# A change to a kernel

A Trainium2 kernel in raw Bass. Each change is traced through the code before it is run; then its result is given, and at the end why.

## The inputs

From the reference program:

~~~python
D_MODEL = 1024
BATCH = 1
SEQ = 2048
DEPTH = 1
DEC_BATCH = 8
DEC_SEQ = 8
PAST_LEN = 8192
PAGE_SIZE = 128
HEAD_DIM = 64
H_A = 8
Q_LORA = 384
KV_LORA = 256
QK_NOPE = 64
QK_ROPE = 32
V_HEAD = 64
H_B = 4
DILATED_PATTERNS = ((128, 1), (512, 4), (2048, 16))
WIN_MAX = 2048
ROT_DIM = HEAD_DIM // 4
H_C = 4
N_MEM = 256
MIX_A = H_A * V_HEAD
MIX_B = H_B * HEAD_DIM
MIX_C = H_C * HEAD_DIM
MIX_WIDTH = MIX_A + MIX_B + MIX_C
ROPE_THETA = 500000.0
EPS = 1e-6
Q_BLOCK = 128
ATT_SCALE = HEAD_DIM ** -0.5
MLA_SCALE = (QK_NOPE + QK_ROPE) ** -0.5
PROJ_SIZES = (Q_LORA, KV_LORA, QK_ROPE, MIX_B, MIX_B, MIX_B, MIX_C, MIX_WIDTH)
D_PROJ = sum(PROJ_SIZES)
SPLIT_POINTS = tuple(int(c) for c in np.cumsum(PROJ_SIZES)[:-1])
kernel_name = 'hymba_mla_dilated_memxattn_decode_step'
_drawn_inputs = setup_inputs
def setup_inputs(seed: int = 0) -> dict:
    key = jax.random.key(seed)
    ks = jax.random.split(key, 21)
    n_pages = PAST_LEN // PAGE_SIZE
    n_used = DEC_BATCH * n_pages
    n_pool = n_used + n_used // 4
    buf_len = min(WIN_MAX, PAST_LEN)
    def normal(k, shape, scale=1.0):
        return jax.random.normal(k, shape, jnp.float32) * scale
    def gain(k, n):
        return 1.0 + normal(k, (DEPTH, n), 0.01)
    page_table = jax.random.permutation(ks[5], n_pool)[:n_used].reshape(DEC_BATCH, n_pages).astype(jnp.int32)
    return {
        'x_prompt': normal(ks[0], (BATCH, SEQ, D_MODEL)),
        'x_sample': normal(ks[1], (DEC_BATCH, DEC_SEQ, D_MODEL)),
        'mem_prompt': normal(ks[2], (BATCH, N_MEM, D_MODEL)),
        'cache_ckv': normal(ks[3], (DEPTH, n_pool, PAGE_SIZE, KV_LORA)),
        'cache_krope': normal(ks[4], (DEPTH, n_pool, PAGE_SIZE, QK_ROPE)),
        'page_table': page_table,
        'cache_win_k': normal(ks[6], (DEPTH, DEC_BATCH, buf_len, H_B, HEAD_DIM)),
        'cache_win_v': normal(ks[7], (DEPTH, DEC_BATCH, buf_len, H_B, HEAD_DIM)),
        'cache_mem_k': normal(ks[8], (DEPTH, DEC_BATCH, N_MEM, H_C, HEAD_DIM)),
        'cache_mem_v': normal(ks[9], (DEPTH, DEC_BATCH, N_MEM, H_C, HEAD_DIM)),
        'norm_in': gain(ks[10], D_MODEL),
        'w_in': normal(ks[11], (DEPTH, D_MODEL, D_PROJ), D_MODEL ** -0.5),
        'q_a_norm': gain(ks[12], Q_LORA),
        'w_uq': normal(ks[13], (DEPTH, Q_LORA, H_A, QK_NOPE + QK_ROPE), Q_LORA ** -0.5),
        'kv_a_norm': gain(ks[14], KV_LORA),
        'w_uk': normal(ks[15], (DEPTH, KV_LORA, H_A, QK_NOPE), KV_LORA ** -0.5),
        'w_uv': normal(ks[16], (DEPTH, KV_LORA, H_A, V_HEAD), KV_LORA ** -0.5),
        'mem_norm': gain(ks[17], D_MODEL),
        'w_mem_kv': normal(ks[18], (DEPTH, D_MODEL, 2 * MIX_C), D_MODEL ** -0.5),
        'w_out': normal(ks[19], (DEPTH, MIX_WIDTH, D_MODEL), MIX_WIDTH ** -0.5),
        'norm_final': 1.0 + normal(ks[20], (D_MODEL,), 0.01),
    }
def setup_inputs(seed=0):
    import zlib
    import numpy as np
    out = dict(_drawn_inputs(seed))
    spreads = {}
    factors = {'cache_ckv': 7.248,
     'cache_krope': 8.0,
     'norm_in': 5.728,
     'q_a_norm': 8.0,
     'kv_a_norm': 5.792,
     'mem_norm': 5.769,
     'norm_final': 5.872}
    for name, (base, spread) in spreads.items():
        noise = np.random.default_rng([zlib.crc32(name.encode()), seed]).standard_normal(out[name].shape)
        drawn = base * np.exp(spread * noise) if base else spread * noise
        out[name] = jnp.asarray(drawn.astype(out[name].dtype))
    for name, factor in factors.items():
        out[name] = (out[name] * factor).astype(out[name].dtype)
    return out
~~~

## The kernel

This version passes the check below. Parts that the changes do not touch are left out, as marked.

~~~python
from contextlib import ExitStack
import numpy as np
import concourse.bass as bass
from concourse import mybir
F32 = mybir.dt.float32
F32R = mybir.dt.float32r
I32 = mybir.dt.int32
ALU = mybir.AluOpType
ACT = mybir.ActivationFunctionType
AXX = mybir.AxisListType.X
P = 128
D = 1024
DK = D // P
SEQ = 2048
NT_PROMPT = SEQ // P
DEC_B, DEC_T = 8, 8
NS = DEC_B * DEC_T
NT = NT_PROMPT + 1
TOK = NT * P
H_A, NOPE, ROPE, VH = 8, 64, 32, 64
QL, KVL = 384, 256
H_B, H_C, HD = 4, 4, 64
# ... lines 23 to 25 left out
PAGE, N_PAGES, PAST = 128, 64, 8192
# ... lines 27 to 34 left out
NC = len(CHUNKS)
# ... lines 36 to 56 left out
def memory_keys_values(nc, io, mkT, mv):
    with ExitStack() as stack:
        b = Buffers(nc, stack, "mem")
        MT = NMEM // P
# ... lines 61 to 67 left out
        acc = b.ps("acc", [P, MT, 512])
# ... lines 69 to 86 left out
        def _(act):
# ... lines 88 to 93 left out
            for t in range(MT):
                act.wait_ge(proj_done, t + 1)
                act.activation(kv[:, t, :], acc[:, t, :], ACT.Copy, scale=r[:, t:t + 1]).then_inc(kv_done, 1)
# ... lines 97 to 99 left out
        def _(dve):
# ... lines 101 to 106 left out
            dve.reciprocal(r[:], sq[:]).then_inc(r_done, 1)
# ... lines 108 to 122 left out
def input_projection(nc, io, in_rms):
    with ExitStack() as stack:
# ... lines 125 to 141 left out
        ckv = b.sb("ckv", [P, 2, KVL])
# ... lines 143 to 150 left out
        acc = b.ps("acc", [P, NC, 512])
# ... lines 152 to 166 left out
        def _(sp):
            sp.dma_start(gain[:], io["in_gain"]).then_inc(consts, 16)
            sp.dma_start(ident[:], io["ident"]).then_inc(consts, 16)
            sp.dma_start(kv_gain[:], io["kv_gain"].rearrange("(o n) -> o n", o=1).broadcast_to([P, KVL])).then_inc(consts, 16)
            sp.dma_start(q_gain[:], io["q_gain"].rearrange("(o n) -> o n", o=1).broadcast_to([P, QL])).then_inc(consts, 16)
            def load(n, k, u):
                sp.wait_ge(x_low, n + 1)
                sp.wait_ge(rope_done, n + 1)
                sp.dma_start(x_raw[:, u, :, :], io["xT"].rearrange("(k p) t -> p k t", p=P)[:, :, bass.ds(n * P, P)]).then_inc(x_loaded[u], 16)
                sp.dma_start(rot[:, u, :], io["rot"][bass.ds(n * P, P), :]).then_inc(x_loaded[u], 16)
                sp.wait_ge(rows_used, n + 1)
                sp.dma_start(rows[:, u, :], io["x"][bass.ds(n * P, P), :]).then_inc(rows_loaded[u], 16)
# ... lines 179 to 189 left out
        def _(pool):
            def store(n, u):
# ... lines 192 to 194 left out
                pool.dma_start(io["ckv_out"][t, :], ckv[:, u, :]).then_inc(stored, 16)
# ... lines 196 to 218 left out
        def _(act):
# ... lines 220 to 226 left out
            def tile(n, k, u, last=False):
# ... lines 228 to 232 left out
                act.activation(junk[:, QL:], acc[:, 1, 0:KVL], ACT.Square, accum_out=ss[:, u, 2:3]).then_inc(stats_done, 1)
# ... lines 234 to 242 left out
                act.activation(kr_in[:, u, :], acc[:, 0, QL:QL + ROPE], ACT.Copy, scale=r[:, u, 0:1]).then_inc(act_evac, 1)
                act.wait_ge(dve_evac, n * 2 + 4)
                act.activation(qkb[:, u, 0:H_B, :], acc[:, 1, KVL:].rearrange("p (h d) -> p h d", d=HD), ACT.Copy, scale=r[:, u, 0:1]).then_inc(act_evac, 1)
                act.wait_ge(proj_done, n * NC + 2 * NC + 3)
                act.activation(qkb[:, u, H_B:, :], acc[:, 2, 0:256].rearrange("p (h d) -> p h d", d=HD), ACT.Copy, scale=r[:, u, 0:1])
                act.activation(vb[:, u, :], acc[:, 2, 256:512], ACT.Copy, scale=r[:, u, 0:1]).then_inc(act_evac, 1)
                act.wait_ge(proj_done, n * NC + 2 * NC + 4)
                act.activation(qc[:, u, :], acc[:, 3, 0:256], ACT.Copy, scale=r[:, u, 0:1]).then_inc(act_evac, 1)
# ... lines 251 to 259 left out
        def _(dve):
# ... lines 261 to 267 left out
            def tile(n, u, last=False):
                links = [0]
                def link(ins):
                    links[0] += 1
                    ins.then_inc(chain, 1)
# ... lines 273 to 284 left out
                dve.tensor_copy(in_rms[:, bass.ds(n, 1)], r[:, u, 0:1]).then_inc(r_done, 1)
                dve.wait_ge(staging_free, n + 1)
                dve.scalar_tensor_tensor(cq[:, u, :], acc[:, 0, 0:QL], r[:, u, 1:2], q_gain[:], ALU.mult, ALU.mult).then_inc(dve_evac, 1)
                dve.scalar_tensor_tensor(ckv[:, u, :], acc[:, 1, 0:KVL], r[:, u, 2:3], kv_gain[:], ALU.mult, ALU.mult).then_inc(dve_evac, 1)
# ... lines 289 to 291 left out
                for j, (a, t) in enumerate(((x1, c16), (x2, s16), (x2, c16), (x1, s16))):
                    ins = dve.tensor_tensor(rt[:, j, :], a, t, ALU.mult)
# ... lines 294 to 300 left out
                for j, (a, t) in enumerate(((y1, c8), (y2, s8), (y2, c8), (y1, s8))):
                    ins = dve.tensor_tensor(bt[:, j, :, :], a, t, ALU.mult)
# ... lines 303 to 371 left out
def prompt_windows_and_memory(nc, io, mkT, mv):
    REC = 256 + 2 * H_B
    NBUF = 4
    with ExitStack() as stack:
# ... lines 376 to 385 left out
        probs = b.sb("probs", [P, 2, H_B, 2 * P])
# ... lines 387 to 394 left out
        total = b.sb("total", [P, H_B])
# ... lines 396 to 399 left out
        outs = b.ps("outs", [P, 2, 512])
# ... lines 401 to 406 left out
        top_done, copied, scaled_sums, total_done, inverted, shares, weighted_done, pair_added, mem_inverted = (
            b.sem(n) for n in ("top_done", "copied", "scaled_sums", "total_done", "inverted", "shares",
# ... lines 409 to 418 left out
        def run(eng, slot, drain):
# ... lines 420 to 441 left out
        def _(sp):
# ... lines 443 to 448 left out
            def slot(w, i, q, s, seg, stages, first):
# ... lines 450 to 466 left out
                if 3 in stages:
# ... lines 468 to 474 left out
                    else:
                        c0 = MIX_A if seg == "d1" else MIX_A + 256
                        sp.dma_start(io["mix"][bass.ds(v * P, P), c0:c0 + 256], out[:, u, :]).then_inc(stored[u], 16)
# ... lines 478 to 562 left out
        def _(dve):
            dve.wait_ge(loaded, 64)
            dve.wait_ge(zeroed, 1)
            def link(ins, done, v):
                ins.then_inc(done, 1)
                dve.wait_ge(done, v + 1)
            def slot(w, i, q, s, seg, stages, first):
                base = s * NT_PROMPT
                if 0 in stages:
                    n, u = blocks_of(seg, q, first), q % 2
                    dve.wait_ge(scores_done, base + w + 1)
                    if not (s == 0 and first and q < 2):
                        dve.wait_ge(turned_done, base + w - 1)
                    if not (s == 0 and first):
# ... lines 577 to 579 left out
                    for h in range(H_B):
                        m = dve.tensor_tensor_reduce(probs[:, u, h, (2 - n) * P:], scores[:, u, h % 2, h // 2, (2 - n) * P:],
# ... lines 582 to 592 left out
                if 2 in stages:
# ... lines 594 to 596 left out
                    if seg in ("d16", "d4"):
                        dve.tensor_copy(rec[:, qv, 0, 0:256], outs[:, u, 0:256]).then_inc(result_done, 1)
                    elif seg == "d1":
                        dve.wait_ge(part_done, v + 1)
                        link(dve.tensor_copy(rec[:, qv, 0, 0:256], outs[:, u, 0:256]), copied, v)
                        link(dve.tensor_tensor(sums[:], part[:, qv, :, :], rec[:, qv, :, 256 + H_B:], ALU.mult), scaled_sums, v)
                        link(dve.tensor_reduce(total[:], sums[:].rearrange("p g h -> p h g"), AXX, ALU.add), total_done, v)
                        link(dve.reciprocal(total[:], total[:]), inverted, v)
                        link(dve.tensor_tensor(part[:, qv, :, :], part[:, qv, :, :],
                                               total[:].rearrange("p (o h) -> p o h", o=1).broadcast_to([P, 3, H_B]), ALU.mult), shares, v)
                        for g in range(3):
                            ins = dve.tensor_tensor(weighted[:, g, :].rearrange("p (h d) -> p h d", d=HD),
                                                    rec[:, qv, g, 0:256].rearrange("p (h d) -> p h d", d=HD),
                                                    part[:, qv, g, :].rearrange("p (h o) -> p h o", o=1).broadcast_to([P, H_B, HD]), ALU.mult)
                        link(ins, weighted_done, v)
                        link(dve.tensor_tensor(added[:], weighted[:, 0, :], weighted[:, 1, :], ALU.add), pair_added, v)
                        dve.tensor_tensor(out[:, qv, :], added[:], weighted[:, 2, :], ALU.add).then_inc(result_done, 1)
                    else:
                        link(dve.reciprocal(total[:], rec[:, qv, 0, 256 + H_B:]), mem_inverted, v)
                        dve.tensor_tensor(out[:, qv, :].rearrange("p (h d) -> p h d", d=HD),
                                          outs[:, u, 0:256].rearrange("p (h d) -> p h d", d=HD),
                                          total[:].rearrange("p (h o) -> p h o", o=1).broadcast_to([P, H_B, HD]), ALU.mult).then_inc(result_done, 1)
                if 1 in stages:
                    v, qv = w - 1, (q - 1) % NBUF
                    n, u = blocks_of(seg, qv, first and q >= 1), qv % 2
                    dve.wait_ge(turned_done, base + v + 1)
                    if not (s == 0 and first and q < 3):
# ... lines 624 to 626 left out
def prompt_latent_attention(nc, io):
    NQ = NT_PROMPT
    CH = 4
    LAG = 2
    RING = LAG + 1
# ... lines 632 to 636 left out
    with ExitStack() as stack:
        b = Buffers(nc, stack, "mla")
        cqT = b.sb("cqT", [P, QL // P, SEQ])
        ckvT = b.sb("ckvT", [P, KVL // P, SEQ])
# ... lines 641 to 644 left out
        w_k = b.sb("w_k", [P, KVL // P, NOPE])
        w_v = b.sb("w_v", [P, KVL // P, H_A, VH])
# ... lines 647 to 651 left out
        probs = b.sb("probs", [P, RING, SEQ])
# ... lines 653 to 655 left out
        total = b.sb("total", [P, NQ])
        inv = b.sb("inv", [P, 2])
# ... lines 658 to 661 left out
        outs = b.ps("outs", [P, 2, 512])
# ... lines 663 to 667 left out
        turned_done, turned_act, turned_dve, pv_done, inverted, result_done = (
            b.sem(n) for n in ("turned_done", "turned_act", "turned_dve", "pv_done", "inverted", "result_done"))
        zeroed, rot_made, out_free, stored = b.sem("zeroed"), b.sem("rot_made"), b.sem("out_free"), b.sem("stored")
        block = stack.enter_context(nc.Block())
        def steps(p):
            left = list(range(tiles[p])) if p < NQ else []
            t = p - LAG
            found = [("turn", t, 0)] if 0 <= t < NQ else []
            found += [("score", p, c) for c in left[:1]]
            if p > LAG:
                found.append(("value", t - 1, tiles[t - 1] - 1))
            left = left[1:]
            if 0 <= t < NQ:
                for g in range(1, tiles[t]):
                    found.append(("turn", t, g))
                    found += [("score", p, c) for c in left[:1]]
                    left = left[1:]
                    found.append(("value", t, g - 1))
            return found + [("score", p, c) for c in left]
        @block.sync
        def _(sp):
            feat = io["featT"].rearrange("(f p) t -> p f t", p=P)
            sp.dma_start(ckvT[:], feat[:, FB_CKV:FB_CKV + 2, 0:SEQ]).then_inc(v_ready, 16)
            for k in range(KVL // P):
# ... lines 692 to 697 left out
            with sp.Fori(0, H_A) as h:
                sp.wait_ge(w_used, h + 1)
                for dst, name in ((w_q, "w_uq"), (w_k, "w_uk")):
                    sp.dma_start(dst[:], io[name][bass.ds(h, 1), :, :].rearrange("o (k p) n -> p (o k) n", p=P)).then_inc(w_loaded, 16)
        @block.gpsimd
        def _(pool):
            pool.sem_inc(out_free, 1)
            with pool.Fori(0, H_A) as h:
                pool.wait_ge(result_done, h * NQ + NQ + 2)
                pool.dma_start(io["mix"].rearrange("(i p) c -> p i c", p=P)[:, 0:NQ, bass.ds(h * VH, VH)], out[:]).then_inc(stored, 16)
# ... lines 708 to 710 left out
        def _(pe):
# ... lines 712 to 714 left out
            pe.wait_ge(v_ready, 16 + 16 * (KVL // P))
            for t in range(NQ):
                if t >= 4:
                    pe.wait_ge(v_done, t - 3)
                for k in range(KVL // P):
                    mm = pe.matmul(scores[:, t % 4, :], ckvT[:, k, t * P:(t + 1) * P], w_v[:, k, :, :].rearrange("p h n -> p (h n)"),
                                   start=k == 0, stop=k == KVL // P - 1)
# ... lines 722 to 724 left out
            def project(h):
# ... lines 726 to 732 left out
                for c in range(4):
# ... lines 734 to 736 left out
                    for k in range(KVL // P):
                        mm = pe.matmul(scores[0:NOPE, c, :], w_k[:, k, :], ckvT[:, k, cols], start=k == 0, stop=k == KVL // P - 1)
                    mm.then_inc(proj_done, 1)
            def score(h, p, c):
                m, i = first_of[p] + c, order[p]
                if m == 0:
                    pe.wait_ge(k_done, h * 4 + 4)
                if m >= 4:
                    pe.wait_ge(masked, h * NCH + m - 3 + 1)
                n = min(CH, i + 1 - CH * c) * P
                pe.matmul(scores[:, m % 4, 0:n], qT[:, i * P:(i + 1) * P], kT[:, c * 512:c * 512 + n], start=True, stop=True).then_inc(scores_done, 1)
            def turn(h, p, g):
# ... lines 749 to 752 left out
                for j in range(min(CH, i + 1 - CH * g)):
                    mm = pe.transpose(turned[:, m % 2, j, :], probs[:, p % RING, (CH * g + j) * P:(CH * g + j + 1) * P], ident[:])
                mm.then_inc(turned_done, 1)
            def value(h, p, g):
                m, i = first_of[p] + g, order[p]
                pe.wait_ge((turned_act, turned_dve)[m % 2], h * (NCH // 2) + m // 2 + 2)
                if g == 0:
                    pe.wait_ge(result_done, h * NQ + p + 1)
                for j in range(min(CH, i + 1 - CH * g)):
                    at = CH * g + j
                    mm = pe.matmul(outs[:, p % 2, 0:VH], probsT[:, m % 2, j, :], val[:, at, bass.ds(h, 1), :].rearrange("p o d -> p (o d)"), start=at == 0, stop=at == i)
                mm.then_inc(pv_done, 1)
            with pe.Fori(0, H_A) as h:
                project(h)
                for p in range(NQ + LAG + 1):
                    for what, t, c in steps(p):
                        {"score": score, "turn": turn, "value": value}[what](h, t, c)
# ... lines 770 to 772 left out
        def _(act):
            act.sem_inc(turned_act, 1)
            act.wait_ge(loaded, 80)
            with act.Fori(0, H_A) as h:
# ... lines 777 to 782 left out
                for p in range(NQ + LAG):
                    for what, t, g in steps(p):
                        m = first_of[t] + g
                        if what == "turn" and m % 2 == 0:
# ... lines 787 to 790 left out
                    if p < NQ:
                        act.wait_ge(biased, h * NQ + p + 1)
                        u, i = p % RING, order[p]
                        pr = probs[:, u, 0:(i + 1) * P]
                        act.activation(pr, pr, ACT.Exp, bias=bias[:, u:u + 1], scale=MLA_SCALE, accum_out=total[:, i:i + 1]).then_inc(exp_done, 1)
        @block.vector
        def _(dve):
# ... lines 798 to 806 left out
            def link(ins, done, n):
                ins.then_inc(done, 1)
                dve.wait_ge(done, n + 1)
            with dve.Fori(0, H_A) as h:
# ... lines 811 to 816 left out
                for p in range(NQ + LAG + 1):
                    for what, t, c in steps(p):
                        m, u = first_of[t] + c, t % RING
                        if what == "score":
# ... lines 821 to 826 left out
                            dve.tensor_tensor_reduce(probs[:, u, c * 512:c * 512 + n], scores[:, m % 4, 0:n], add, 1.0, LOWEST,
# ... lines 828 to 832 left out
                        if what == "turn" and m % 2 == 1:
# ... lines 834 to 837 left out
                    if p > LAG:
# ... lines 839 to 843 left out
                        link(dve.reciprocal(inv[:, u:u + 1], total[:, i:i + 1]), inverted, h * NQ + v)
                        dve.tensor_scalar(out[:, i, :], outs[:, u, 0:VH], inv[:, u:u + 1], None, ALU.mult).then_inc(result_done, 1)
def sample_queries(nc, io, q_lat, q_rot):
    new = slice(SEQ, SEQ + NS)
    with ExitStack() as stack:
# ... lines 849 to 851 left out
        w_kT = b.sb("w_kT", [NOPE, H_A, KVL])
# ... lines 853 to 859 left out
        loaded, zeroed, q_done, nope_done, rot_made, lat_done, all_done, padded, pad_stored = (
            b.sem(n) for n in ("loaded", "zeroed", "q_done", "nope_done", "rot_made", "lat_done", "all_done", "padded", "pad_stored"))
# ... lines 862 to 876 left out
        def _(pe):
# ... lines 878 to 883 left out
            for c in range(2):
                for h in range(H_A):
                    mm = pe.matmul(lat_ps[:, c, h, :], w_kT[:, h, c * P:(c + 1) * P], nope[:, h, :], start=True, stop=True)
                mm.then_inc(lat_done, 1)
        @block.scalar
        def _(act):
            act.wait_ge(q_done, 1)
            act.activation(nope[:], q_ps[0:NOPE, :, :], ACT.Copy).then_inc(nope_done, 1)
            act.wait_ge(lat_done, 1)
            act.activation(q_lat[:, 0, :, :], lat_ps[:, 0, :, :], ACT.Copy).then_inc(all_done, 1)
        @block.vector
        def _(dve):
# ... lines 896 to 904 left out
            dve.wait_ge(lat_done, 2)
            dve.tensor_copy(q_lat[:, 1, :, :], lat_ps[:, 1, :, :]).then_inc(all_done, 1)
def sample_windows_and_memory(nc, io):
    SPARSE, DENSE = 6, 4
    NTL = SPARSE + DENSE
    KEYS = NTL * P + DEC_T
    Q = H_B * DEC_T
    K_LOADS, V_LOADS = (DEC_T + 2) * 16, (DEC_T + 3) * 16
    new = slice(SEQ, SEQ + NS)
    with ExitStack() as stack:
# ... lines 915 to 922 left out
        q_win = b.sb("q_win", [P, 2, 2, Q])
        q_mem = b.sb("q_mem", [P, 2, 2, Q])
        mask = b.sb("mask", [Q, KEYS])
        mult = b.sb("mult", [Q, KEYS])
        ident = b.sb("ident", [P, P])
        own_head = b.sb("own_head", [P, 2 * H_B])
        p_win = b.sb("p_win", [Q, 2, KEYS])
        p_mem = b.sb("p_mem", [Q, 2, NMEM])
        top, bias, total, inv = (b.sb(n, [Q, 2, 2]) for n in ("top", "bias", "total", "inv"))
        pT = b.sb("pT", [P, 2, NTL + 3, Q])
        result = b.sb("result", [Q, DEC_B, 512])
        turned = b.ps("turned", [P, 2, 4, P])
        s_win = b.ps("s_win", [Q, 3 * 512])
        s_mem = b.ps("s_mem", [Q, 512])
        p_turned = b.ps("p_turned", [P, 16, Q])
        outs = b.ps("outs", [Q, 2, 256])
# ... lines 939 to 945 left out
        ready_to_weigh, p_done, pT_done, pv_done, inverted, result_done, stored = (
            b.sem(n) for n in ("ready_to_weigh", "p_done", "pT_done", "pv_done", "inverted", "result_done", "stored"))
        block = stack.enter_context(nc.Block())
        def run(eng, slot):
            slot(0, 0, 0, back=False)
            with eng.Fori(0, (DEC_B - 2) // 2) as i:
                slot(i * 2 + 1, i, 1)
                slot(i * 2 + 2, i + 1, 0)
            slot(DEC_B - 1, (DEC_B - 1) // 2, 1)
            slot(DEC_B, DEC_B // 2, 0, front=False)
        TURNS = [(hp, t0, t1) for hp in range(2) for t0, t1 in ((0, 4), (4, 8), (8, 10))]
        @block.sync
        def _(sp):
# ... lines 959 to 963 left out
            def load_rows(dst, name, n, u, loaded):
                one = bass.ds(n, 1)
# ... lines 966 to 970 left out
            def load(n, u):
                sp.wait_ge(scores_done, n + 1)
                load_rows(k_rows, "win_k", n, u, k_loaded)
                sp.dma_start(mem_kT[:, u, :, :], io["mem_kT"][bass.ds(n, 1), :, :].rearrange("o (h p) m -> p (o h) m", p=P)).then_inc(k_loaded[u], 16)
                sp.wait_ge(pv_done, n + 1)
                load_rows(v_rows, "win_v", n, u, v_loaded)
                sp.dma_start(v_new[:, u, :], io["wv_out"][bass.ds(n * DEC_T + SEQ, DEC_T), :]).then_inc(v_loaded[u], 16)
                sp.dma_start(mem_v[:, u, :, :], io["mem_v"][bass.ds(n, 1), :, :].rearrange("o (g p) c -> p (o g) c", p=P)).then_inc(v_loaded[u], 16)
            with sp.Fori(0, DEC_B // 2) as i:
                load(i * 2, 0)
                load(i * 2 + 1, 1)
            sp.wait_ge(result_done, 2 * DEC_B + 2)
# ... lines 983 to 990 left out
        def _(pool):
            pool.wait_ge(consts, 112)
            def stage(n, u):
                pool.wait_ge(scores_done, n + 1)
                t = bass.ds(n * DEC_T, DEC_T)
                pool.tensor_copy(kT[:, u, :, NTL * P:], kbT[:, :, t])
                for dst, src in ((q_win, qbT), (q_mem, qcT)):
                    ins = pool.tensor_tensor(dst[:, u, :, :].rearrange("p g (h t) -> p g h t", t=DEC_T),
                                             src[:, :, t].rearrange("p g (o t) -> p g o t", o=1).broadcast_to([P, 2, H_B, DEC_T]),
                                             own_head[:].rearrange("p (g h o) -> p g h o", g=2, o=1).broadcast_to([P, 2, H_B, DEC_T]), ALU.mult)
                ins.then_inc(staged, 1)
            with pool.Fori(0, DEC_B // 2) as i:
# ... lines 1003 to 1005 left out
        def _(pe):
# ... lines 1007 to 1009 left out
            def slot(n, k, u, front=True, back=True):
# ... lines 1011 to 1028 left out
                if back:
# ... lines 1030 to 1034 left out
                    for t in range(NTL):
                        pe.transpose(p_turned[:, t, :], p_win[:, w, t * P:(t + 1) * P], ident[0:Q, 0:Q])
                    pe.transpose(p_turned[0:DEC_T, NTL, :], p_win[:, w, NTL * P:], ident[0:Q, 0:Q])
                    for t in range(2):
                        mm = pe.transpose(p_turned[:, NTL + 1 + t, :], p_mem[:, w, t * P:(t + 1) * P], ident[0:Q, 0:Q])
# ... lines 1040 to 1043 left out
                    for t in range(NTL):
                        pe.matmul(outs[:, 0, :], pT[:, w, t, :], v_rows[:, w, t, :], start=t == 0, stop=False)
                    pe.matmul(outs[:, 0, :], pT[0:DEC_T, w, NTL, :], v_new[:, w, :], start=False, stop=True)
                    for t in range(2):
                        mm = pe.matmul(outs[:, 1, :], pT[:, w, NTL + 1 + t, :], mem_v[:, w, t, :], start=t == 0, stop=t == 1)
                    mm.then_inc(pv_done, 1)
            run(pe, slot)
        def key_turns(n, u, eng, parity, copy, done):
            for m, (hp, t0, t1) in enumerate(TURNS):
                if m % 2 == parity:
                    eng.wait_ge(kT_turned, n * 6 + m + 1)
                    eng.wait_ge(scores_done, n + 1)
                    copy(kT[:, u, hp, t0 * P:t1 * P].rearrange("p (t k) -> p t k", k=P), turned[:, parity, 0:t1 - t0, :]).then_inc(done, 1)
        @block.scalar
        def _(act):
            act.sem_inc(kT_act, 1)
            act.sem_inc(mem_exp, 1)
            def slot(n, k, u, front=True, back=True):
                if front:
# ... lines 1063 to 1065 left out
                    act.activation(p_mem[:, u, :], s_mem[:, 0:NMEM], ACT.Exp, bias=bias[:, u, 1:2], scale=ATT_SCALE,
                                   accum_out=total[:, u, 1:2]).then_inc(mem_exp, 1)
            run(act, slot)
        @block.vector
        def _(dve):
# ... lines 1071 to 1075 left out
            def slot(n, k, u, front=True, back=True):
# ... lines 1077 to 1079 left out
                if back:
                    dve.wait_ge(p_done, n)
                    dve.wait_ge(pv_done, n)
                    dve.tensor_copy(pT[:, w, 0:NTL, :], p_turned[:, 0:NTL, :])
                    dve.tensor_copy(pT[0:DEC_T, w, NTL, :], p_turned[0:DEC_T, NTL, :])
                    dve.tensor_copy(pT[:, w, NTL + 1:, :], p_turned[:, NTL + 1:NTL + 3, :]).then_inc(pT_done, 1)
                if front:
# ... lines 1087 to 1095 left out
                    dve.tensor_tensor_reduce(p_win[:, u, :], p_win[:, u, :], mult[:], 1.0, 0.0, ALU.mult, ALU.add,
                                             total[:, u, 0:1]).then_inc(weighted, 1)
                if back:
                    dve.wait_ge(pv_done, n + 2)
                    dve.reciprocal(inv[:, w, :], total[:, w, :]).then_inc(inverted, 1)
                    dve.wait_ge(inverted, n)
                    for branch in range(2):
                        dve.tensor_scalar(result[:, bass.ds(n - 1, 1), 256 * branch:256 * branch + 256].rearrange("p o c -> p (o c)"),
                                          outs[:, branch, :], inv[:, w, branch:branch + 1], None, ALU.mult).then_inc(result_done, 1)
            run(dve, slot)
def sample_latent_attention(nc, io, q_lat, q_rot):
    GP = 8
    NG = N_PAGES // GP
    KEYS = GP * PAGE
    Q = H_A * DEC_T
    AHEAD = 4
    QUADS = GP // 4
    TURNS = [(q, c) for q in range(QUADS) for c in range(2)] + ["rot"]
    NTURN = len(TURNS)
    new = slice(SEQ, SEQ + NS)
    with ExitStack() as stack:
        b = Buffers(nc, stack, "dec")
        pages = b.sb("pages", [1, DEC_B * N_PAGES], I32)
        ident = b.sb("ident", [P, P])
        new_mask = b.sb("new_mask", [Q, DEC_T])
        ckv_new = b.sb("ckv_new", [DEC_T, DEC_B, KVL])
# ... lines 1122 to 1124 left out
        ckv = b.sb("ckv", [P, AHEAD, GP, KVL])
        kr = b.sb("kr", [P, AHEAD, QUADS, P])
# ... lines 1127 to 1132 left out
        v1 = b.sb("v1", [DEC_T, KVL])
        probs = b.sb("probs", [Q, 2, KEYS])
        p_new = b.sb("p_new", [Q, DEC_T])
        pT = b.sb("pT", [P, 2, GP, Q])
        pT_new = b.sb("pT_new", [DEC_T, Q])
        group_top = b.sb("group_top", [Q, 2])
        top, bias, drop, shrink, part = (b.sb(n, [Q, 2]) for n in ("top", "bias", "drop", "shrink", "part"))
        part_new, total, inv = (b.sb(n, [Q, 1]) for n in ("part_new", "total", "inv"))
        acc = b.sb("acc", [Q, KVL])
        lat = b.sb("lat", [Q, KVL])
        latT = b.sb("latT", [P, 2, H_A, NS])
        out = b.sb("out", [NS, MIX_A])
        turned = b.ps("turned", [P, 2, 4, P])
        scores = b.ps("scores", [Q, QUADS, 512])
        s_new = b.ps("s_new", [Q, 512])
        p_turned = b.ps("p_turned", [P, GP, Q])
        outs = b.ps("outs", [Q, 512])
        small = b.ps("small", [P, 512])
        consts, zeroed, staged, rest_staged, next_seq = (b.sem(n) for n in ("consts", "zeroed", "staged", "rest_staged", "next_seq"))
        paged = [b.sem(f"paged{i}") for i in range(AHEAD)]
        kr_paged = [b.sem(f"kr_paged{i}") for i in range(AHEAD)]
        k_turned, k_act, k_dve, scores_done, new_masked = (
            b.sem(n) for n in ("k_turned", "k_act", "k_dve", "scores_done", "new_masked"))
        group_max, max_done, biased, exp_done, shrink_done = (
            b.sem(n) for n in ("group_max", "max_done", "biased", "exp_done", "shrink_done"))
        p_done, pT_done, pv_done, acc_done, inverted, lat_done, lat_turned, lat_kept = (
            b.sem(n) for n in ("p_done", "pT_done", "pv_done", "acc_done", "inverted", "lat_done", "lat_turned", "lat_kept"))
# ... lines 1160 to 1172 stand in the diff
        def _(sp):
            feat = io["featT"].rearrange("(f p) t -> p f t", p=P)
            sp.dma_start(pages[:], io["pages"]).then_inc(consts, 16)
            sp.wait_ge(consts, 16)
            def load(s, g, u):
                n = s * NG + g
                for j in range(GP):
                    if j == 0:
                        sp.wait_ge(pv_done, n + 1)
                    page = page_index(sp, n, j)
                    sp.dma_start(ckv[:, u, j, :], io["cache_ckv"][bass.ds(page, 1), :, :].rearrange("o p c -> (o p) c")).then_inc(paged[u], 16)
            sp.dma_start(ident[:], io["ident"]).then_inc(zeroed, 16)
            sp.dma_start(new_mask[:], io["new_mask"]).then_inc(zeroed, 16)
# ... lines 1186 to 1189 left out
            with sp.Fori(0, DEC_B) as s:
                with sp.Fori(0, NG // AHEAD) as i:
                    for u in range(AHEAD):
                        load(s, i * AHEAD + u, u)
# ... lines 1194 to 1197 left out
        def _(pool):
# ... lines 1199 to 1201 left out
            with pool.Fori(0, DEC_B) as s:
                pool.wait_ge(scores_done, s * NG + 1)
                t = bass.ds(s * DEC_T, DEC_T)
# ... lines 1205 to 1208 left out
                pool.tensor_copy(v1[:], ckv_new[:, bass.ds(s, 1), :].rearrange("t o c -> t (o c)")).then_inc(rest_staged, 1)
        @block.tensor
        def _(pe):
            pe.sem_inc(scores_done, 1)
            pe.sem_inc(pv_done, AHEAD)
            pe.wait_ge(zeroed, 96)
            flat = lambda ap: ap.rearrange("p h t -> p (h t)")
            def turn_key(s, g, j):
                u, m, what = g % AHEAD, NTURN * g + j, TURNS[j]
                if j == 0:
                    pe.wait_ge(paged[u], (s * (NG // AHEAD) + g // AHEAD) * 16 * GP + 16 * GP)
                if what == "rot":
                    pe.wait_ge(kr_paged[u], (s * (NG // AHEAD) + g // AHEAD) * 16 * GP + 16 * GP)
                pe.wait_ge((k_act, k_dve)[m % 2], s * (NG * NTURN // 2) + m // 2 + 1)
                if what == "rot":
                    for q in range(QUADS):
                        mm = pe.transpose(turned[:, m % 2, q, :], kr[:, u, q, :], ident[:])
                else:
                    for p in range(4):
                        mm = pe.transpose(turned[:, m % 2, p, :], ckv[:, u, 4 * what[0] + p, what[1] * P:(what[1] + 1) * P], ident[:])
                mm.then_inc(k_turned, 1)
            def score(s, g, q):
                u, done = g % 2, NTURN * (g + 1)
                if q == 0:
                    pe.wait_ge(k_act, s * (NG * NTURN // 2) + (done + 1) // 2 + 1)
                    pe.wait_ge(k_dve, s * (NG * NTURN // 2) + done // 2 + 1)
                    pe.wait_ge(exp_done, s * NG + g + 1)
                if g == 0 and q == 0:
                    pe.wait_ge(rest_staged, s + 1)
                    for c in range(2):
                        pe.matmul(s_new[:, 0:DEC_T], flat(q1[:, c, :, :]), k1[:, c, :], start=c == 0, stop=False)
                    pe.matmul(s_new[:, 0:DEC_T], flat(q2[:, 0, :, :]), k2[:], start=False, stop=True)
                by_key = scores[:, q, :].rearrange("h (jp s) -> h s jp", s=4)
                for r in range(4):
                    pe.matmul(by_key[:, r, :], flat(q2[:, r, :, :]), krT[:, u, q, :], start=r == 0, stop=False)
                for c in range(2):
                    mm = pe.matmul(scores[:, q, :], flat(q1[:, c, :, :]), ckvT[:, u, c, q * 512:(q + 1) * 512], start=False, stop=c == 1)
                if q == QUADS - 1:
                    mm.then_inc(scores_done, 1)
            def turn_probs(s, g):
                u = g % 2
                pe.wait_ge(exp_done, s * NG + g + 2)
                pe.wait_ge(pT_done, s * NG + g + 1)
                pe.sem_inc(staged_probs, 1)
                if g == 0:
                    pe.transpose(small[0:DEC_T, 0:Q], p_new[:], ident[0:Q, 0:Q])
                for j in range(GP):
                    mm = pe.transpose(p_turned[:, j, :], probs[:, u, j * P:(j + 1) * P], ident[0:Q, 0:Q])
                mm.then_inc(p_done, 1)
            def value(s, g):
                u = g % 2
# ... lines 1260 to 1289 stand in the diff
                    mm = pe.matmul(scores[:, 0, h * VH:(h + 1) * VH], latT[:, c, h, :], w_v[:, h * 2 + c, :], start=c == 0, stop=c == 1)
            mm.then_inc(out_done, 1)
        def key_copy(s, g, j, eng, parity, copy, done):
            u, m, what = g % 2, NTURN * g + j, TURNS[j]
            if m % 2 == parity:
                eng.wait_ge(k_turned, s * (NG * NTURN) + m + 1)
                if what == "rot":
                    copy(krT[:, u, :, :], turned[:, parity, 0:QUADS, :]).then_inc(done, 1)
                else:
                    copy(ckvT[:, u, what[1], what[0] * 512:(what[0] + 1) * 512].rearrange("p (j k) -> p j k", k=P),
                         turned[:, parity, :, :]).then_inc(done, 1)
        @block.scalar
        def _(act):
# ... lines 1303 to 1305 left out
            def exponentials(s, g):
                u = g % 2
                act.wait_ge(biased, s * NG + g + 1)
                if g == 0:
                    act.activation(p_new[:], p_new[:], ACT.Exp, bias=bias[:, u:u + 1], scale=MLA_SCALE, accum_out=part_new[:])
                else:
                    act.activation(shrink[:, u:u + 1], drop[:, u:u + 1], ACT.Exp, scale=MLA_SCALE)
                act.activation(probs[:, u, :], scores[:].rearrange("h q k -> h (q k)"), ACT.Exp, bias=bias[:, u:u + 1],
                               scale=MLA_SCALE, accum_out=part[:, u:u + 1]).then_inc(exp_done, 1)
            def load_rotary(s, g, j):
                n, u = s * NG + g, g % AHEAD
                if j == 0:
                    act.wait_ge(pv_done, n + 1)
# ... lines 1319 to 1335 stand in the diff
            for g in range(2):
                for page in range(GP):
                    load_rotary(0, g, page)
            for j in range(NTURN):
                keep_key(0, 0, j)
            run(act, sequence)
        @block.vector
        def _(dve):
            dve.sem_inc(k_dve, 1)
            dve.sem_inc(pT_done, 1)
            dve.sem_inc(acc_done, 1)
            dve.sem_inc(lat_kept, 1)
            for lo in (32, 64, 96):
                ins = dve.memset(krT_new[lo:lo + 32, :], 0.0)
            ins.then_inc(staged, 1)
            dve.wait_ge(zeroed, 96)
            def maxima(s, g):
                u, n = g % 2, s * NG + g
# ... lines 1354 to 1369 left out
            def keep_probs(s, g):
                u, n = g % 2, s * NG + g
                dve.wait_ge(p_done, n + 1)
                if g == 0:
                    dve.tensor_copy(pT_new[:], small[0:DEC_T, 0:Q])
                dve.tensor_copy(pT[:, u, :, :], p_turned[:]).then_inc(pT_done, 1)
            def accumulate(s, g):
                u, n = g % 2, s * NG + g
                dve.wait_ge(pv_done, n + 1 + AHEAD)
                if g == 0:
                    dve.tensor_tensor(total[:], part[:, u:u + 1], part_new[:], ALU.add)
                    dve.tensor_copy(acc[:], outs[:, 0:KVL]).then_inc(acc_done, 1)
                else:
# ... lines 1383 to 1414 stand in the diff
    RAW = 4
    with ExitStack() as stack:
        b = Buffers(nc, stack, "fin")
        wg_hi, wg_lo, wo_hi, wo_lo = (b.sb(n, [P, DK, D], F32R) for n in ("wg_hi", "wg_lo", "wo_hi", "wo_lo"))
        w_raw = b.sb("w_raw", [P, RAW, D])
        gain = b.sb("gain", [P, DK])
        f_gain = b.sb("f_gain", [P, D])
        ident = b.sb("ident", [P, P])
        x_raw = b.sb("x_raw", [P, DK, P])
        x_hi = b.sb("x_hi", [P, DK, P], F32R)
        x_lo = b.sb("x_lo", [P, DK, P], F32R)
        rows = b.sb("rows", [P, 2, D])
        mix = b.sb("mix", [P, D])
# ... lines 1428 to 1442 left out
        summed, squared, meansq, root, inverted, normed, stored, out_free = (
            b.sem(n) for n in ("summed", "squared", "meansq", "root", "inverted", "normed", "stored", "out_free"))
# ... lines 1445 to 1447 left out
        def _(sp):
# ... lines 1449 to 1451 left out
            def load(n, u):
                t = bass.ds(n * P, P)
# ... lines 1454 to 1465 left out
            with sp.Fori(0, NT_PROMPT // 2) as i:
# ... lines 1467 to 1469 left out
        def _(pool):
            pool.sem_inc(out_free, 1)
            with pool.Fori(0, NT) as n:
                pool.wait_ge(normed, n + 3)
                pool.dma_start(io["y_out"][bass.ds(n * P, P), :], out[:]).then_inc(stored, 16)
                pool.wait_ge(stored, n * 16 + 16)
                pool.sem_inc(out_free, 1)
        def run(eng, slot):
            slot(0, 0, 0, back=False)
            with eng.Fori(0, (NT - 3) // 2) as i:
# ... lines 1480 to 1519 left out
        def _(dve):
# ... lines 1521 to 1532 left out
            def split(n, u):
                dve.wait_ge(x_high, n + 1)
                dve.tensor_tensor(x_lo[:], x_raw[:], x_hi[:].bitcast(F32), ALU.subtract)
                dve.tensor_copy(rms[:, u:u + 1], in_rms[:, bass.ds(n, 1)]).then_inc(x_low, 1)
# ... lines 1537 to 1539 left out
            def slot(n, k, u, front=True, ahead=True, back=True):
# ... lines 1541 to 1550 left out
                if back:
# ... lines 1552 to 1560 left out
                    dve.reciprocal(r[:, w:w + 1], sq[:, w:w + 1]).then_inc(inverted, 1)
                    dve.wait_ge(inverted, n)
# ... lines 1563 to 1566 left out
        def _(pe):
# ... lines 1568 to 1578 left out
            def turn(n):
# ... lines 1580 to 1604 left out
            with pe.Fori(1, NT) as n:
                gates(n, 0)
                turn(n - 1)
                gates(n, 1)
                project(n - 1)
            turn(NT - 1)
# ... lines 1611 to 1630 left out
def angles(positions, half):
    inv = np.power(np.float32(500000.0), -np.arange(half, dtype=np.float32) / np.float32(half)).astype(np.float32)
    return (positions.astype(np.float32)[:, None] * inv[None, :]).astype(np.float32)
def window_multiplicity():
    rows = [16 * (16 * g + p % 16) + p // 16 for g in range(6) for p in range(P)] + list(range(1536, WIN + DEC_T))
    mult = np.zeros((DEC_T, len(rows)), np.float32)
# ... lines 1637 to 1647 left out
    mult = window_multiplicity()
# ... lines 1649 to 1660 left out
OUTS = {"y_out": (TOK, D), "ckv_out": (TOK, KVL), "kr_out": (TOK, ROPE), "wk_out": (TOK, 256), "wv_out": (TOK, 256),
        "mk_out": (NMEM, 256), "mv_out": (NMEM, 256)}
def kernel(x_prompt, x_sample, mem_prompt, cache_ckv, cache_krope, page_table, cache_win_k, cache_win_v,
# ... lines 1664 to 1676 left out
    data = {
# ... lines 1678 to 1684 left out
        "win_k": f(cache_win_k)[0].reshape(DEC_B, WIN, 256), "win_v": f(cache_win_v)[0].reshape(DEC_B, WIN, 256),
        "mem_kT": f(cache_mem_k)[0].reshape(DEC_B, NMEM, 256).transpose(0, 2, 1),
        "mem_v": f(cache_mem_v)[0].reshape(DEC_B, NMEM, 256),
# ... lines 1688 to 1701 left out
    y, ckv, kr, wk, wv, mk, mvo = (np.asarray(res[n]) for n in OUTS)
    new = slice(SEQ, SEQ + NS)
    return (y[:SEQ].reshape(1, SEQ, D), y[new].reshape(DEC_B, DEC_T, D),
            ckv[:SEQ].reshape(1, 1, SEQ, KVL), kr[:SEQ].reshape(1, 1, SEQ, ROPE),
            wk[:SEQ].reshape(1, 1, SEQ, H_B, HD), wv[:SEQ].reshape(1, 1, SEQ, H_B, HD),
            mk.reshape(1, 1, NMEM, H_C, HD), mvo.reshape(1, 1, NMEM, H_C, HD),
            ckv[new].reshape(1, DEC_B, DEC_T, KVL), kr[new].reshape(1, DEC_B, DEC_T, ROPE),
            wk[new].reshape(1, DEC_B, DEC_T, H_B, HD), wv[new].reshape(1, DEC_B, DEC_T, H_B, HD))
~~~

## The check

Each version is built for the chip and then run in the instruction-level simulator with its race detector on. The run must end, and the outputs must be finite and agree with the reference within bounds. A version can fail by a data race, a semaphore race, a deadlock, NaN or inf, wrong values, a read of memory that it has not written, or a refusal by the build. The simulator fills memory that was never written with NaN and refuses most reads of bytes that still belong to an earlier tile.

## Change 1, to the kernel above

~~~diff
--- before.py
+++ after.py
@@ -1160,13 +1160,17 @@
         staged_probs, out_done, out_kept, stored = (
             b.sem(n) for n in ("staged_probs", "out_done", "out_kept", "stored"))
         block = stack.enter_context(nc.Block())
-        def steps(g, last):
+        def steps(g, first, last):
             found = [("turn", 0), ("turn", 1), ("score", 0), ("turn", 2), ("score", 1), ("turn", 3), ("probs", g - 1), ("turn", 4), ("value", g - 1)]
-            return [(what, j) for what, j in found if not (what == "turn" and last and g == NG - 1) and j >= 0]
+            if g == 1 and not first:
+                found.insert(2, ("latent", -1))
+            skipped = ("turn",) if last and g == NG - 1 else ("probs", "value") if first and g == 0 else ()
+            return [(what, j) for what, j in found if what not in skipped]
         def page_index(eng, n, j):
             return eng.value_load(pages[0:1, bass.ds(n * GP + j, 1)], min_val=0, max_val=io["cache_ckv"].shape[0] - 1)
         def run(eng, sequence):
-            with eng.Fori(0, DEC_B - 1) as s:
+            sequence(0, first=True)
+            with eng.Fori(1, DEC_B - 1) as s:
                 sequence(s)
             sequence(DEC_B - 1, last=True)
         @block.sync
@@ -1260,30 +1264,34 @@
                 pe.wait_ge(pT_done, s * NG + g + 2)
                 pe.wait_ge(acc_done, s * NG + g + 1)
                 for j in range(GP):
-                    mm = pe.matmul(outs[:, 0:KVL], pT[:, u, j, :], ckv[:, g % AHEAD, j, :], start=j == 0, stop=j == GP - 1 and g > 0)
+                    mm = pe.matmul(outs[:, 0:KVL], pT[:, u, j, :], ckv[:, g % AHEAD, j, :], start=j == 0, stop=j == GP - 1 and g != 0)
                 if g == 0:
                     mm = pe.matmul(outs[:, 0:KVL], pT_new[:], v1[:], start=False, stop=True)
                 mm.then_inc(pv_done, 1)
-            def sequence(s, last=False):
-                for g in range(NG):
-                    for what, j in steps(g, last):
-                        if what == "turn":
-                            turn_key(s, g + 1, j)
-                        elif what == "score":
-                            score(s, g, j)
-                        else:
-                            {"probs": turn_probs, "value": value}[what](s, j)
-                turn_probs(s, NG - 1)
-                value(s, NG - 1)
+            def turn_latent(s):
                 pe.wait_ge(lat_done, s + 1)
                 pe.wait_ge(lat_kept, s + 1)
                 pe.sem_inc(staged_probs, 1)
                 for c in range(2):
                     mm = pe.transpose(small[:, 64 + c * Q:64 + (c + 1) * Q], lat[:, c * P:(c + 1) * P], ident[0:Q, 0:Q])
                 mm.then_inc(lat_turned, 1)
+            def sequence(s, first=False, last=False):
+                for g in range(NG):
+                    for what, j in steps(g, first, last):
+                        if what == "turn":
+                            turn_key(s, g + 1, j)
+                        elif what == "latent":
+                            turn_latent(s + j)
+                        elif what == "score":
+                            score(s, g, j)
+                        else:
+                            {"probs": turn_probs, "value": value}[what](s, j)
             for j in range(NTURN):
                 turn_key(0, 0, j)
             run(pe, sequence)
+            turn_probs(DEC_B - 1, NG - 1)
+            value(DEC_B - 1, NG - 1)
+            turn_latent(DEC_B - 1)
             pe.wait_ge(lat_kept, DEC_B + 1)
             for h in range(H_A):
                 for c in range(2):
@@ -1319,17 +1327,18 @@
                 page = page_index(act, n, j)
                 act.dma_start(kr[32 * (j % 4):32 * (j % 4) + 32, u, j // 4, :],
                               io["cache_kr"][bass.ds(page, 1), :, :].rearrange("o (p s) d -> (o p) (s d)", s=4)).then_inc(kr_paged[u], 16)
-            def sequence(s, last=False):
+            def sequence(s, first=False, last=False):
                 for g in range(NG):
                     left = [] if last and g >= NG - 2 else list(range(GP))
-                    for what, j in steps(g, last):
+                    for what, j in steps(g, first, last):
                         if what == "turn":
                             keep_key(s, g + 1, j)
                         if what == "score" and j == QUADS - 1:
                             exponentials(s, g)
-                        for page in left[:2 if what == "score" else 1]:
+                        now = {("turn", 1): 3, ("turn", 2): 3}.get((what, j), 0)
+                        for page in left[:now]:
                             load_rotary(s, g + 2, page)
-                        left = left[2 if what == "score" else 1:]
+                        left = left[now:]
                     for page in left:
                         load_rotary(s, g + 2, page)
             act.wait_ge(consts, 16)
@@ -1383,32 +1392,40 @@
                     dve.wait_ge(acc_done, n + 1)
                     dve.scalar_tensor_tensor(total[:], total[:], shrink[:, u:u + 1], part[:, u:u + 1], ALU.mult, ALU.add)
                     dve.scalar_tensor_tensor(acc[:], acc[:], shrink[:, u:u + 1], outs[:, 0:KVL], ALU.mult, ALU.add).then_inc(acc_done, 1)
+            def normalise(s):
+                dve.wait_ge(acc_done, s * NG + NG + 1)
+                dve.reciprocal(inv[:], total[:]).then_inc(inverted, 1)
+                dve.wait_ge(inverted, s + 1)
+                dve.tensor_scalar(lat[:], acc[:], inv[:], None, ALU.mult).then_inc(lat_done, 1)
+            def keep_latent(s):
+                dve.wait_ge(lat_turned, s + 1)
+                for c in range(2):
+                    ins = dve.tensor_copy(latT[:, c, :, bass.ds(s * DEC_T, DEC_T)],
+                                          small[:, 64 + c * Q:64 + (c + 1) * Q].rearrange("p (h t) -> p h t", t=DEC_T))
+                ins.then_inc(lat_kept, 1)
             keep_key = lambda s, g, j: key_copy(s, g, j, dve, 1, dve.tensor_copy, k_dve)
-            def sequence(s, last=False):
+            def sequence(s, first=False, last=False):
                 for g in range(NG):
-                    for what, j in steps(g, last):
+                    for what, j in steps(g, first, last):
                         if what == "turn":
                             keep_key(s, g + 1, j)
                         elif what == "probs":
                             keep_probs(s, j)
                         elif what == "value":
                             accumulate(s, j)
+                            if j == -1:
+                                normalise(s - 1)
+                        elif what == "latent":
+                            keep_latent(s + j)
                         elif j == QUADS - 1:
                             maxima(s, g)
-                keep_probs(s, NG - 1)
-                accumulate(s, NG - 1)
-                dve.wait_ge(acc_done, s * NG + NG + 1)
-                dve.reciprocal(inv[:], total[:]).then_inc(inverted, 1)
-                dve.wait_ge(inverted, s + 1)
-                dve.tensor_scalar(lat[:], acc[:], inv[:], None, ALU.mult).then_inc(lat_done, 1)
-                dve.wait_ge(lat_turned, s + 1)
-                for c in range(2):
-                    ins = dve.tensor_copy(latT[:, c, :, bass.ds(s * DEC_T, DEC_T)],
-                                          small[:, 64 + c * Q:64 + (c + 1) * Q].rearrange("p (h t) -> p h t", t=DEC_T))
-                ins.then_inc(lat_kept, 1)
             for j in range(NTURN):
                 keep_key(0, 0, j)
             run(dve, sequence)
+            keep_probs(DEC_B - 1, NG - 1)
+            accumulate(DEC_B - 1, NG - 1)
+            normalise(DEC_B - 1)
+            keep_latent(DEC_B - 1)
             dve.wait_ge(out_done, 1)
             dve.tensor_copy(out[:], scores[:, 0, :]).then_inc(out_kept, 1)
 def output_projection(nc, io, in_rms):
~~~

### Trace

1. The diff, hunk by hunk.
- `steps`, `run`: gains `first`; a "latent" step at index 2 of g = 1; ("probs", −1) and ("value", −1) now run at g = 0 of the next sequence; sequence 0 is peeled.
- PE: `stop` uses `g != 0`; `turn_latent` writes `small[:, 64:192]`; the tail moves after `run`. Touches `lat_done`, `lat_kept`, `lat_turned`.
- ACT: `load_rotary` is reissued 3 + 3 + 2 per group; `kr`, `kr_paged`, `pv_done`.
- DVE: `normalise` and `keep_latent` split out; `total`, `acc`, `inv`, `lat`, `latT`, `small`.

2. Sizes. NG = 8, GP = 8, AHEAD = 4, QUADS = 2, NTURN = 5, Q = 64. Let n = 8s + g. `small` is [128, 512] fp32, 2 KiB per partition, one PSUM bank.

3. Index −1. For s = 1, j = −1: u = −1 % 2 = 1, −1 % 4 = 3, n = 7, the same as (0, 7). `stop` is true at j = 7 because −1 != 0. `value` waits `pT_done` ≥ 9 and `acc_done` ≥ 8, as the old (0, 7) did. `accumulate` takes the else branch. The indices agree.

4. New order for s > 0.
- g = 0: turn 0, turn 1, score 0, turn 2, score 1, turn 3, probs −1, turn 4, value −1.
- g = 1: turn 0, turn 1, latent, score 0, turn 2, score 1, turn 3, probs 0, turn 4, value 0.
- For s = 7, g = 7 the turns are skipped and the tail handles (7, 7).
Each of probs, value and latent still runs once per group or sequence: 64, 64 and 8 times.

5. Does `normalise(s−1)` see the finished sums? DVE runs `accumulate(s,−1)`, which raises `acc_done` to 1 + 8s. `normalise` waits `(s−1)*8 + 9` = 8s + 1, so it waits on that completion; s = 1 gives 9, s = 7 gives 57, and the tail gives 65. `accumulate(s,0)` overwrites `acc` and `total` only after `pv_done` ≥ 8s + 5. That count follows `value(s,0)`, which is issued after PE's wait `lat_done` ≥ s in `turn_latent(s−1)`. The overwrite is therefore ordered after the reads. `lat` is rewritten by `normalise(s)` after DVE has passed `lat_turned` ≥ s, which closes that reuse.

6. Bank `small`, first pair: can the `turn_latent(s−1)` write meet `keep_probs(s−1,0)`'s read of `small[0:8, 0:64]`? That read precedes the `pT_done` increment that `value(s−1,0)` waited on a whole sequence earlier. Closed. `turn_latent(s−1)` also waits `lat_kept` ≥ s. The initial 1 plus `keep_latent(0..s−2)` gives s, which orders it after the previous latent copy.

7. Bank `small`, second pair. `keep_latent(s−1)` reads `small[:, 64:192]` on all 128 partitions at step latent of g = 1. `turn_probs(s,0)` later in the same g writes `pe.transpose(small[0:DEC_T, 0:Q], p_new[:], ...)`, quadrant 0 of the same bank. The Trainium skill, "PSUM — Partial Sum Buffer", says two engines on one bank and quadrant collide even on disjoint columns. Is the write ordered after the read completes?
- Direct waits of `turn_probs(s,0)`: `exp_done` ≥ 8s + 2 and `pT_done` ≥ 8s + 1. The first is `exponentials(s,0)`; the second is met by `keep_probs(s,−1)` (1 + 8s). Both come from g = 0, before `keep_latent`. There is no `lat_kept` wait.
- Earlier PE waits in g = 1, for s = 1, turning group 2 (m = 10 to 14): DVE copies odd m. `k_dve` = 1 + count of odd copies, with 20 per sequence. Copy m = 11 makes 27 and copy m = 13 makes 28.
- turn 3 (m = 13) waits `k_dve` ≥ 20 + 6 + 1 = 27, which is the copy of m = 11 at turn 1, issued before `keep_latent`.
- score(1,1,0) waits `k_dve` ≥ 20 + 5 + 1 = 26, earlier still, and `exp_done` ≥ 10, from g = 0.
- turn 2 (m = 12) waits `k_act` ≥ 27, ACT's copy of m = 10, which waited only on `k_turned`.
- The DMA waits `paged` and `kr_paged` derive from `pv_done` of earlier groups.
DVE's order in g = 1 is copy 11, `keep_latent`, `maxima(s,1)`, copy 13, `keep_probs(s,0)`. No increment from `keep_latent` or later reaches PE before the transpose. The same offsets hold for s = 4 (87) and s = 7 (147). In the old code `keep_latent(s−1)` ended the sequence, and PE's `k_dve` wait for a later copy stood between it and this transpose. That link is gone. The PE write and the DVE read of bank `small`, quadrant 0, are unordered from s = 1 onward.

8. ACT state moved across the boundary. `exponentials(s,0)` writes `part[:,0]` and `part_new`, and `accumulate(s,−1)` reads `part[:,1]` and `shrink[:,1]`, which are different columns. `exponentials(s,1)` rewrites column 1 after `biased` from `maxima(s,1)`, which DVE issues after `accumulate(s,−1)` and after `normalise`'s wait on `acc_done`. The body of `maxima` (lines 1354 to 1369) is left out.

9. Rotary loads and deadlock. `load_rotary(s, g+2, 0)` now comes after ACT's step turn 1 of g and waits `pv_done` ≥ n + 3. With the initial 4, that needs n − 1 values, which is `value(n−2)`, issued in step g − 1. For g = 0, s = 1 it needs 11, that is groups 0 to 6; `value(0,6)` runs in g = 7 of sequence 0. It is met. For (1,1) it needs 12, from `value(1,−1)` in g = 0, which needs nothing from ACT's g = 1. The slot (g+2) % 4 was last read by the rot turn of group n − 2, before that value. Loads number 3 + 3 + 2 = 8, so the `kr_paged` counts stay as they were. SP's `ckv` load for group n waits on value n − 4, and PE needs group n before value n − 2. No cycle arises.

10. Pool staging. `scores_done` ≥ 8s + 1 lets Pool rewrite `q1`, `k1`, `q2` and `v1` after score(s−1,7). `value(s,−1)` does not read `v1`, and `value(s,0)` follows the wait on `rest_staged`. This order is unchanged. No buffer is added, so space is the same.

11. Weighing. Indices, counts and the `acc`, `lat` and `part` reuse all close, and no deadlock appears. The open fault is step 7: the PE transpose into `small[0:8, 0:64]` against DVE's copy out of `small[:, 64:192]`, in one bank and quadrant with no semaphore chain. In time the copy will usually finish first, but nothing printed orders it, and it is first met at s = 1, g = 1. The forecast is a PSUM bank conflict reported as a data race.

Verdict before the run: it fails with a data race (chance of passing: 22 in 100).

### Result

The version failed with a data race.

~~~text
PsumBankConflict: PSUM bank conflict (core 0): PE WRITE(dec_small) and the earlier DVE READ(dec_small) both use PSUM bank 7, partitions 0-31, and nothing orders them: the earlier instruction is DVE instruction #3023 and engine PE is only synchronized with DVE instructions through #3021.
Prior Instruction I-12802 : DVE TensorCopy out=[dt.float32@dec_latT_set:R[DVE_tmp_12807][[1024, 128], [64, 8], [1, 8]]] in=[dt.float32@dec_small_set+128:[[512, 128], [1, 64]]]  update:S[dec_lat_kept]++1
Current Instruction I-8251 :  PE Matmult out=[dt.float32@dec_small_set:[[512, 8], [1, 64]]] in=[dt.float32@dec_ident_set:[[128, 64], [1, 64]], dt.float32@dec_p_new_set:[[8, 64], [1, 8]]] start_tensor_calc=True stop_tensor_calc=True is_transpose=True tile_size=(64, 32) tile_position=(0, 0) 
~~~

## Trying a fix

Step 7 found it. The message's DVE `TensorCopy` at `dec_small_set+128`, #3023, is `keep_latent`'s second copy (64 + Q = 128), raising `lat_kept`. The PE transpose of `p_new` is in `turn_probs(s, 0)`; PE is synchronized only through #3021. That function needs a `lat_kept` wait.

~~~diff
--- before.py
+++ after.py
@@ -1254,4 +1254,6 @@
                 pe.wait_ge(exp_done, s * NG + g + 2)
                 pe.wait_ge(pT_done, s * NG + g + 1)
+                if g == 0:
+                    pe.wait_ge(lat_kept, s + 1)
                 pe.sem_inc(staged_probs, 1)
                 if g == 0:
~~~

The initial 1 plus `keep_latent(0)` to `keep_latent(s - 1)` makes exactly s + 1, so the transpose follows the copy. Sequence 0 passes on the initial increment. `turn_latent(s - 1)` precedes the wait on PE, so no cycle arises, and the next increment needs `turn_latent(s)`, which follows the wait. No space is added. The remaining risk is a second fault hidden by this one, perhaps in the left-out body of `maxima`; the other printed reuses close. Chance of passing: 88 in 100.

The patched version passed the check.

The run confirms that one wait on `lat_kept` clears the reported pair, and the check found no second fault; the patched version was not run on a chip. It cures the fault and keeps the change whole. It gives up a possible overlap of DVE's latent copy with the transposes of `turn_probs(s, 0)`, those into `p_turned` included. No other printed place needs the same wait.

## Why change 1 failed

The deciding rule is from the Trainium skill, "PSUM — Partial Sum Buffer": two engines on one bank and quadrant collide even on disjoint columns. Before the change, `keep_latent` ended its sequence, so PE's `k_dve` waits in the next one covered it. On a chip an overlap in time would raise `PSUM_COLLISION`, status 1004, and could corrupt `latT`; whether the two overlap is not run.

The trace in hindsight. Step 7 decided it: it listed PE's waits before the transpose and found none reaching `keep_latent`. Its counts hold: 26 and 27 for s = 1, then 87 and 147.

Some steps rest on left-out lines. Step 7 assumed initial values of 1 for `exp_done` and `k_act`, and ACT's `keep_key`. Step 8 lacked the body of `maxima`. Step 10 inferred Pool's writes to `q1`, `k1` and `q2`. The patched version keeps all of these and passes, so the check found no fault there.

The message does not name s, so "first met at s = 1" is likely. Step 11's "usually finish first" is not run.

To carry over. When a change moves a PSUM read later in a software pipeline, list every other engine's access to that bank and quadrant, disjoint columns included. For each later access, check that its engine first waits, directly or through a chain of other engines' waits, on an increment raised by the moved read or by something ordered after it.
